# A change to a kernel

A Trainium2 kernel in Tile. Each change is traced through the code before it is run; then its result is given, and at the end why.

## The inputs

From the reference program:

~~~python
D_MODEL = 1024
BATCH = 1
SEQ = 1024
DEPTH = 1
CHUNK = 64
Q_BLOCK = 128
SB_WIDTH = D_MODEL // 2
SB_HEAD_DIM = 64
SB_HEADS = SB_WIDTH // SB_HEAD_DIM
ML_WIDTH = D_MODEL - SB_WIDTH
ML_HEADS = 4
ML_HEAD_DIM = ML_WIDTH // ML_HEADS
MIX_WIDTH = SB_WIDTH + ML_WIDTH
CONV_WIDTH = 4
IN_SIZES = (SB_WIDTH, SB_WIDTH, SB_WIDTH, 2 * ML_WIDTH, ML_WIDTH, ML_WIDTH, ML_HEADS, ML_HEADS)
IN_WIDTH = 3 * SB_WIDTH + 4 * ML_WIDTH + 2 * ML_HEADS
PEER_HEADS = 8
PEER_NKEYS = 128
PEER_EXPERTS = PEER_NKEYS * PEER_NKEYS
PEER_TOPK = 16
PEER_QDIM = 256
PEER_HALF = PEER_QDIM // 2
PEER_TOKEN_BLOCK = 128
N_MOD = 6
EPS = 1e-6
kernel_name = "hybrid_stickbreak_mlstm_peer_adaln"
_drawn_inputs = setup_inputs
def setup_inputs(seed: int = 0) -> dict:
    key = jax.random.key(seed)
    ks = jax.random.split(key, 20)
    nrm = jax.random.normal
    D = D_MODEL
    return {
        "x": nrm(ks[0], (BATCH, SEQ, D), jnp.float32),
        "c": nrm(ks[1], (BATCH, D), jnp.float32),
        "w_ada": nrm(ks[2], (DEPTH, D, N_MOD * D), jnp.float32) * (0.5 * D ** -0.5),
        "b_ada": nrm(ks[3], (DEPTH, N_MOD * D), jnp.float32) * 0.02,
        "g_norm1": 1.0 + 0.02 * nrm(ks[4], (DEPTH, D), jnp.float32),
        "w_in": nrm(ks[5], (DEPTH, D, IN_WIDTH), jnp.float32) * D ** -0.5,
        "b_igate": 0.1 * nrm(ks[6], (DEPTH, ML_HEADS), jnp.float32),
        "b_fgate": 3.0 + 3.0 * jax.random.uniform(ks[7], (DEPTH, ML_HEADS), jnp.float32),
        "conv_w": nrm(ks[8], (DEPTH, CONV_WIDTH, 2 * ML_WIDTH), jnp.float32) * CONV_WIDTH ** -0.5,
        "g_q_sb": 1.0 + 0.02 * nrm(ks[9], (DEPTH, SB_HEAD_DIM), jnp.float32),
        "g_k_sb": 1.0 + 0.02 * nrm(ks[10], (DEPTH, SB_HEAD_DIM), jnp.float32),
        "g_out_sb": 1.0 + 0.02 * nrm(ks[11], (DEPTH, SB_HEADS, SB_HEAD_DIM), jnp.float32),
        "g_out_ml": 1.0 + 0.02 * nrm(ks[12], (DEPTH, ML_HEADS, ML_HEAD_DIM), jnp.float32),
        "w_out": nrm(ks[13], (DEPTH, MIX_WIDTH, D), jnp.float32) * MIX_WIDTH ** -0.5,
        "g_norm2": 1.0 + 0.02 * nrm(ks[14], (DEPTH, D), jnp.float32),
        "w_q_peer": nrm(ks[15], (DEPTH, D, PEER_HEADS * PEER_QDIM), jnp.float32) * D ** -0.5,
        "sub_keys": nrm(ks[16], (DEPTH, PEER_HEADS, 2, PEER_NKEYS, PEER_HALF), jnp.float32) * PEER_HALF ** -0.5,
        "expert_u": nrm(ks[17], (DEPTH, PEER_EXPERTS, D), jnp.float32) * D ** -0.5,
        "expert_v": nrm(ks[18], (DEPTH, PEER_EXPERTS, D), jnp.float32),
    }
def setup_inputs(seed=0):
    import zlib
    import numpy as np
    out = dict(_drawn_inputs(seed))
    spreads = {}
    factors = {'g_norm1': 4.454,
     'b_igate': 200.0,
     'g_q_sb': 7.626,
     'g_k_sb': 7.393,
     'g_out_sb': 50.415,
     'g_out_ml': 81.545,
     'g_norm2': 15.128}
    for name, (base, spread) in spreads.items():
        noise = np.random.default_rng([zlib.crc32(name.encode()), seed]).standard_normal(out[name].shape)
        drawn = base * np.exp(spread * noise) if base else spread * noise
        out[name] = __import__('jax').numpy.asarray(drawn.astype(out[name].dtype))
    for name, factor in factors.items():
        out[name] = (out[name] * factor).astype(out[name].dtype)
    return out
~~~

## The kernel

This version passes the check below. Parts that the changes do not touch are left out, as marked.

~~~python
from contextlib import ExitStack
from itertools import islice
import concourse.bass as bass
import concourse.tile as tile
from concourse import mybir
from concourse.masks import make_identity
F32 = mybir.dt.float32
F32R = mybir.dt.float32r
BF16 = mybir.dt.bfloat16
I32 = mybir.dt.int32
U32 = mybir.dt.uint32
AF = mybir.ActivationFunctionType
ALU = mybir.AluOpType
AX = mybir.AxisListType
P = 128
S = 1024
D = 1024
KB = D // P
H = 512
NT = S // P
ND = 640
G = S - ND
# ... lines 23 to 40 stand in the diff
CNT = [16, 8, 5, 4, 3, 2, 2, 2] + [1] * 8
START = [sum(CNT[:r]) for r in range(17)]
NCAND = START[16]
def woven(*parts):
    live = [[g, 0, n] for g, n in parts]
    while live:
        x = min(live, key=lambda x: x[1] / x[2])
        step = next(x[0], live)
        if step is live:
            live.remove(x)
        else:
            x[1] += step or 1
            yield step
def weave(*parts):
    run(woven(*parts))
def chain(*gs):
    for g in gs:
        yield from g
def weighed(g, weight):
    for _ in g:
        yield weight
def urgent(tc, g, by):
    end = object()
    while True:
        with tc.high_priority(by):
            step = next(g, end)
        if step is end:
            return
        yield step
def run(g):
    for _ in g:
        pass
class Kernel:
    def __init__(self, ctx, tc, a, outs, dbg=None):
        self.ctx, self.tc, self.nc, self.a, self.outs, self.dbg = ctx, tc, tc.nc, a, outs, dbg
    def split(self, src, hi, lo, hi_eng="s", lo_eng="v"):
        nc = self.nc
        if hi_eng == "s":
            nc.scalar.copy(hi, src)
        else:
            nc.vector.tensor_copy(hi, src)
        e = nc.vector if lo_eng == "v" else nc.gpsimd
        e.tensor_sub(lo, src, hi.bitcast(F32))
    def mm3(self, out, sh, sl, mh, ml, start, stop, skip=False):
        mm = self.nc.tensor.matmul
        mm(out, sh, mh, start=start, stop=False, skip_group_check=skip)
        mm(out, sh, ml, start=False, stop=False, skip_group_check=skip)
        mm(out, sl, mh, start=False, stop=stop, skip_group_check=skip)
    def mm(self, out, st, mv, start, stop, skip=False):
# ... lines 90 to 93 left out
    def dump(self, name, ap, sl=None):
        if self.dbg and name in self.dbg:
            dst = self.dbg[name]
            self.nc.sync.dma_start(dst if sl is None else dst[sl], ap)
# ... lines 98 to 130 left out
        for n, shape in (("g1c", [P, KB]), ("g2c", [P, KB]), ("b_ada_c", [P, 48]), ("gq", [P, 1]), ("gk", [P, 1]),
                         ("gsb", [P, 4]), ("gml", [P, 4]), ("convT", [P, KB, 4]), ("bif", [P, 1])):
# ... lines 133 to 173 left out
    def sigmoid(self, out, x, t, mul=False):
# ... lines 175 to 177 left out
        nc.scalar.activation(t, t, AF.Ln, bias=1.0)
        nc.vector.scalar_tensor_tensor(out=t, in0=x, scalar=0.0, in1=t, op0=ALU.min, op1=ALU.subtract)
        if mul:
            nc.scalar.activation(t, t, AF.Exp)
# ... lines 182 to 193 stand in the diff
        nc.vector.tensor_mul(y, y, t)
        return y
    def weights(self, src, name, pool=None):
        w = pool or self.wp
        wh = w.tile([P, KB, 128], F32R, tag="wh", name=f"wh{name}", bufs=2)
        wl = w.tile([P, KB, 128], F32R, tag="wl", name=f"wl{name}", bufs=2)
        for q in range(4):
            ks = slice(2 * q, 2 * q + 2)
            wf = w.tile([P, 2, 128], F32, tag="wf", name=f"wf{name}_{q}", bufs=3)
            self.nc.sync.dma_start(wf, src[:, ks])
            self.split(wf, wh[:, ks], wl[:, ks], "s", "g")
        return wh, wl
    def start(self, hp, st):
        nc, a, pp = self.nc, self.a, self.pp
        xs = st.tile([P, KB, S], F32, tag="xs", name="xs")
        self.hh = hp.tile([P, KB, S], F32R, tag="hh", name="hh")
        self.hl = hp.tile([P, KB, S], F32R, tag="hl", name="hl")
        for f in range(2):
            fs = slice(f * H, f * H + H)
            ms = pp.tile([P, H], F32, tag="z", name=f"msx{f}")
            for k in range(KB):
                nc.sync.dma_start(xs[:, k, fs], a["xT"][:, k, fs])
                sq = st.tile([P, H], F32, tag="sq", name=f"sqx{f}_{k}", bufs=3)
# ... lines 217 to 243 left out
    def feat(self, nb, name, pool=None, tag="mm"):
        wh, wl = self.weights(self.a["w_in"][nb], name, pool)
        for f in range(2):
            fs = slice(f * H, f * H + H)
            ps = self.pp.tile([P, H], F32, tag=tag, name=f"ip{name}_{f}")
# ... lines 249 to 253 left out
        return [w.tile([P, H], F32R, tag=tag + x, name=f"{tag}{x}{name}", bufs=2) for x in "hl"]
# ... lines 255 to 262 left out
    def proj_sb(self, p):
        nc, w, pp = self.nc, self.wk, self.pp
        kv = []
        for isk in (1, 0):
            qk = self.parts("qk"[isk], f"s{p}")
            for f, ps in self.feat(isk * 4 + p, f"{'qk'[isk]}{p}", tag="mm" if p else "Cy"[isk]):
                nm = f"{'qk'[isk]}{p}_{f}"
                sq = w.tile([P, H], F32, tag="sq", name=f"sq{nm}", bufs=1)
                nc.scalar.activation(sq, ps, AF.Square)
                q = w.tile([P, H], F32, tag="kst", name=f"n{nm}", bufs=4)
                nc.scalar.copy(q, ps)
                ms = pp.tile([P, H], F32, tag="mm" if p else "z", name=f"ms{nm}")
# ... lines 275 to 284 left out
    def proj_v(self, nb, name, v, dst):
        nc, w = self.nc, self.wk
        for f, ps in self.feat(nb, name):
            t = w.tile([P, H], F32, tag="kst", name=f"{name}_{f}", bufs=4)
            nc.scalar.copy(t, ps)
            tp = self.pp.tile([P, H], F32, tag="mm", name=f"t{name}_{f}")
# ... lines 291 to 293 left out
            t = w.tile([P, H], F32, tag="kst", name=f"d{name}_{f}", bufs=4)
# ... lines 295 to 299 left out
    def proj_ml(self, h):
        nc, w = self.nc, self.wk
        kv = []
        for isk in (1, 0):
            b = 4 * isk + h
            tail = None
            hi, lo = self.parts("qk"[isk], f"m{h}")
            kv += [hi, lo]
            for f, ps in self.feat(12 + b, f"c{b}"):
                fs = slice(f * H, f * H + H)
                cr = w.tile([P, H + 3], F32, tag="cr", name=f"craw{b}_{f}", bufs=2)
                if f:
                    nc.vector.tensor_copy(cr[:, 0:3], tail)
                else:
                    nc.vector.memset(cr[:, 0:3], 0.0)
                nc.scalar.copy(cr[:, 3:], ps)
                tail = cr[:, H : H + 3]
                ca = w.tile([P, H], F32, tag="kst", name=f"cacc{b}_{f}", bufs=4)
                nc.scalar.activation(ca, cr[:, 0:H], AF.Copy, scale=self.convT[:, b, 0:1])
                for i in range(1, 4):
                    nc.vector.scalar_tensor_tensor(out=ca, in0=cr[:, i : i + H], scalar=self.convT[:, b, i : i + 1],
                                                   in1=ca, op0=ALU.mult, op1=ALU.add)
                t = w.tile([P, H], F32, tag="kst", name=f"csig{b}_{f}", bufs=4)
                self.sigmoid(ca, ca, t, 128.0 ** -0.5 if isk else 1.0)
                self.keep(ca, f, (hi, lo), self.kvm_d[h] if isk else None, self.qm_d[h])
                yield
        v = self.parts("v", f"m{h}")
        yield from self.proj_v(20 + h, f"vm{h}", v, self.kvm_d[h])
        self.kv["m", h] = kv + [x.rearrange("p (i n) -> p i n", n=P) for x in v]
    def proj_o(self, h):
        nc, w = self.nc, self.wk
        for f, ps in self.feat(24 + h, f"o{h}"):
            o = w.tile([P, H], F32, tag="kst", name=f"o{h}_{f}", bufs=4)
            t = w.tile([P, H], F32, tag="kst", name=f"osig{h}_{f}", bufs=4)
# ... lines 334 to 338 left out
        for f, ps in self.feat(28, "g", pool):
            self.nc.scalar.activation(self.graw[:, f * H : f * H + H], ps[0:36], AF.Identity, bias=self.bif[0:36, 0:1])
    def gates(self):
        nc, w, pp, c = self.nc, self.wk, self.pp, self.cp
        sel = w.tile([4, 4, P], F32, tag="sq", name="sel", bufs=1)
# ... lines 344 to 383 left out
        for T in range(1, NT):
# ... lines 385 to 391 left out
    def stick_step(self, c, j, k, q, v):
        nc, w, pp = self.nc, self.ak, self.pp
        mm = nc.tensor.matmul
        t0, width, q0, C, Y, name = c
        nb = (t0 + width) // P
        nm = f"{name}_{j}"
        off = max(0, j * P - t0)
        n = width - off
        diag, first, last = j * P >= t0, j == nb - 1, j == 0
        z = [pp.tile([P, H], F32, tag="z", name=f"z{nm}_{e}")[:, :n] for e in range(2)]
        ts = slice(q0 + off, q0 + width)
# ... lines 403 to 420 left out
        Cl = C[:, :, off:]
        mm(Cl, self.tri_r, Lh, start=first, stop=False, skip_group_check=True)
        mm(Cl, self.tri_r, Ll, start=False, stop=True, skip_group_check=True)
        W = new("W", 2 if len(v) == 2 else 3)
        nc.vector.tensor_sub(W, zs, Cl)
        if not last:
            mm(Cl, self.cot_r, Lh, start=False, stop=False, skip_group_check=True)
            mm(Cl, self.cot_r, Ll, start=False, stop=True, skip_group_check=True)
        nc.scalar.activation(W, W, AF.Exp)
        parts = [W]
        if len(v) == 2:
# ... lines 432 to 473 stand in the diff
        got = {}
        def get(j):
            if j not in got:
                got[j] = self.ak.tile([P, 2, P], F32, tag=f"kvr{nm[0]}", name=f"kvr{nm}_{j}", bufs=4)
                self.nc.sync.dma_start(got[j], src[:, j])
            return [(got[j][:, x],) for x in range(2)]
        return get
# ... lines 481 to 488 stand in the diff
        if f:
            q = self.load_q(self.qm_d[h][:, t0 - H : t0 - H + n], nmh, n)
            kv = self.stream(self.kvm_d[h], nmh)
            both = pp.tile([P, 2, 256], F32, tag="mm", name=f"nd{nmh}")
            N, dn = both[:, 0, :n], both[:, 1, :n]
        else:
            kh, kl, qh, ql, vh, vl = self.kv["m", h]
            q = qh, ql
            kv = lambda j: [(kh[:, j * P : (j + 1) * P], kl[:, j * P : (j + 1) * P]), (vh[:, j], vl[:, j])]
            N, dn = [pp.tile([P, H], F32, tag="y", name=f"{x}{nmh}")[:, :n] for x in ("num", "den")]
# ... lines 499 to 501 left out
        for j in range(nb):
# ... lines 503 to 506 left out
            first, last = j == 0, j == nb - 1
# ... lines 508 to 522 left out
            if f:
                v = [new(f"v{x}", f"v{x}{nm}", 2, F32R)[:, 0:P] for x in "hl"]
                self.split(k_v[1][0], *v, "s", "g")
            self.mm3(N[:, live], *v, ph[:, live], pl[:, live], first, last, f)
            nc.tensor.matmul(dn[:, live], self.ones_r, ph[:, live], start=first and not f, stop=False, skip_group_check=f)
            nc.tensor.matmul(dn[:, live], self.ones_r, pl[:, live], start=False, stop=last, skip_group_check=f)
            yield
        enm = new("Wh", f"enm{nmh}")[:, :n]
        nc.sync.dma_start(enm, self.enm_d[h, fs].partition_broadcast(P))
        d = new("W", f"d{nmh}")[:, :n]
        nc.scalar.activation(d, dn, AF.Abs)
        nc.vector.tensor_max(d, d, enm)
        nc.scalar.activation(d, d, AF.Ln)
# ... lines 536 to 575 stand in the diff
                nc.scalar.activation(acc, x1, AF.Square)
# ... lines 577 to 593 stand in the diff
            sh = self.mod[:, 24 + k : 25 + k]
            self.shifted(u, sh, h2[0][:, k], h2[1][:, k])
# ... lines 596 to 609 stand in the diff
    def to_tokens(self, i, src, dst, w):
        nc = self.nc
        nm = f"{dst.name}_{i}"
        tp = self.pp.tile([P, H], F32, tag="mm", name=f"tp{nm}")
        for q in range(4):
            nc.tensor.transpose(tp[:, q * P : (q + 1) * P], src[:, q * P : (q + 1) * P], self.ident)
        tk = w.tile([P, H], F32, tag="rq", name=f"tk{nm}", bufs=2)
        nc.scalar.copy(tk, tp)
# ... lines 618 to 641 stand in the diff
                yield 11
    def best(self, src, top, ix, tag, nm, w):
        v = self.nc.vector
        n = src[0].shape[-1]
        tiles = range(len(src))
        rest = [w.tile([P, n], F32, tag=tag, name=f"{tag}{nm}_{i}", bufs=4) for i in tiles]
        for i in tiles:
            v.max(out=top[i][:, 0:8], in_=src[i])
        for i in tiles:
            v.max_index(ix[i][:, 0:8], top[i][:, 0:8], src[i])
        for i in tiles:
            v.match_replace(out=rest[i], in_to_replace=top[i][:, 0:8], in_values=src[i], imm_value=NEG)
        for i in tiles:
            v.max(out=top[i][:, 8:16], in_=rest[i])
        for i in tiles:
# ... lines 657 to 663 stand in the diff
        ixf = new("ixf", 2, 16)
        v.tensor_copy(ixf, tix)
        i1, i2 = ixf[:, :, 0], ixf[:, :, 1]
        cand = new("cand", NCAND)
        for q in range(5):
            n = CNT[q]
            v.tensor_tensor(out=cand[:, :, START[q] : START[q] + n], in0=s1[:, :, q : q + 1].to_broadcast([P, nt, n]),
                            in1=s2[:, :, 0:n], op=ALU.add)
        v.tensor_tensor(out=cand[:, :, START[5] : START[8]].rearrange("p h (a b) -> p h a b", b=2),
                        in0=s1[:, :, 5:8].unsqueeze(3).to_broadcast([P, nt, 3, 2]),
# ... lines 674 to 678 left out
        tiles = range(nt)
        self.best([cand[:, i] for i in tiles], [bs[:, i] for i in tiles], [bp[:, i] for i in tiles], "mr2", nm, w)
        pos = new("pos", 16, dt=BF16)
# ... lines 682 to 698 left out
        v.tensor_sub(pos, pos, stf)
        e2 = dX
        self.lookup(pos, 1, ALU.is_equal, i2, e2, nm, w)
# ... lines 702 to 711 stand in the diff
        v.tensor_reduce(out=sm, in_=g, axis=AX.X, op=ALU.add)
        v.reciprocal(sm, sm)
        v.tensor_tensor(out=g, in0=g, in1=sm.to_broadcast([P, nt, 16]), op=ALU.mult)
    def lookup(self, pos, row, op, val, out, nm, w):
        nc, v = self.nc, self.nc.vector
        bc = [P, pos.shape[1], 16, 16]
# ... lines 718 to 724 stand in the diff
        nc, a, g = self.nc, self.a, self.gp
        half = T == NH
        n = HALF if half else P
        ns = NSEL * n // P
        h2 = g.tile([P, D], F32, tag="gh2", name=f"gh2_{T}", bufs=1)
        nc.sync.dma_start(h2[0:n], self.h2_d[0:n, T])
        idx = self.idx[:, T].rearrange("p h k -> p (h k)")
        gate = self.gate[:, T].rearrange("p h k -> p (h k)")
        if half:
            nc.sync.dma_start(h2[n:P], self.h2_d[0:n, T])
            ix = g.tile([P, NSEL], I32, tag="gix", name="gix", bufs=1)
            gt = g.tile([P, NSEL], F32, tag="ggt", name="ggt", bufs=1)
            for dst, src in ((ix, idx), (gt, gate)):
                nc.vector.tensor_copy(dst[0:n, 0:ns], src[0:n, 0:ns])
                nc.sync.dma_start(dst[n:P, 0:ns], src[0:n, ns:NSEL])
# ... lines 740 to 746 stand in the diff
                                           accum_out=A[:, k : k + 1])
            yield G_STEP
        self.gelu(A, A)
        nc.vector.tensor_mul(A, A, gate)
# ... lines 751 to 768 stand in the diff
        nc.sync.dma_start(self.outs[0][T * P : T * P + n, :], y[0:n])
    def gelu(self, out, x):
        self.nc.scalar.activation(out, x, AF.Gelu)
    def gathers(self):
        for T in ([NH] if HALF else []) + list(range(NH)):
# ... lines 774 to 788 stand in the diff
        for hf in range(0 if T else (P - ND0) // TB, P // TB):
            st = wb.tile([P, P, TB], F32, tag="wst", name=f"wst{T}_{hf}", bufs=2)
            for q in range(TB // 4):
                ts = slice(TB * hf + 4 * q, TB * hf + 4 * q + 4)
                nm = f"{T}_{hf}_{q}"
                o1 = wb.tile([P, P, 4], BF16, tag="wo1", name=f"wo1_{nm}", bufs=4)
                nc.vector.tensor_tensor(out=o1, in0=self.iota_b, in1=i1[:, ts].unsqueeze(1).to_broadcast([P, P, 4]),
                                        op=ALU.is_equal)
                o2 = wb.tile([P, 4, P], F32, tag="wo2", name=f"wo2_{nm}", bufs=4)
                if q % 8 in ACT_HOT:
                    for t in range(4):
                        nc.scalar.activation(o2[:, t], self.iota, AF.Abs, bias=i2n[:, ts.start + t : ts.start + t + 1])
                    nc.scalar.activation(o2, o2, AF.Relu, scale=-1.0, bias=1.0)
                else:
                    nc.vector.tensor_tensor(out=o2, in0=self.iota.unsqueeze(1).to_broadcast([P, 4, P]),
                                            in1=i2g[:, 0, ts].unsqueeze(2).to_broadcast([P, 4, P]), op=ALU.is_equal)
# ... lines 805 to 811 stand in the diff
                yield 1.8
# ... lines 813 to 819 stand in the diff
        for b in range(NB):
            uf = dn.tile([P, KB, P], F32, tag="uf", name=f"uf{b}", bufs=2)
            nc.sync.dma_start(uf, a["UT"][b])
            uh = dn.tile([P, KB, P], F32R, tag="uh", name=f"uh{b}", bufs=2)
            ul = dn.tile([P, KB, P], F32R, tag="ul", name=f"ul{b}", bufs=2)
            self.split(uf, uh, ul, "s", "g")
            vf = dn.tile([P, D], F32, tag="vf", name=f"vf{b}", bufs=1)
            nc.sync.dma_start(vf, a["V"][b * P : (b + 1) * P, :])
            vh = dn.tile([P, D], F32R, tag="vh", name=f"vh{b}", bufs=GB + 1)
            vl = dn.tile([P, D], F32R, tag="vl", name=f"vl{b}", bufs=GB + 1)
            self.split(vf, vh, vl, "s", "g")
            if b % BB == 0:
                wt = dn.tile([P, ND // TB, BB, TB], F32, tag="dw", name=f"dw{b}", bufs=2)
                nc.sync.dma_start(wt, self.w_d[:, :, b : b + BB].rearrange("g i b t -> i g b t"))
# ... lines 834 to 842 stand in the diff
            gh = dn.tile([P, ND], F32R, tag="dgh", name=f"dgh{b}", bufs=GB + 1)
            gl = dn.tile([P, ND], F32R, tag="dgl", name=f"dgl{b}", bufs=GB + 1)
            self.split(g, gh, gl)
            held.append((vh, vl, gh, gl))
            yield 6
            while len(held) > GB or (held and b == NB - 1):
                self.dense_out(yr, y, held[:GB], b <= GB, b == NB - 1 and len(held) <= GB)
                yield 6 * len(held[:GB])
                held = held[GB:]
        for i in range(KB):
            x1 = dn.tile([P, ND], F32, tag="dg", name=f"dx1_{i}", bufs=3)
            nc.sync.dma_start(x1, self.x1_d[i][:, G:])
            for ys, cs in ((yr[i // 2][:, i % 2], slice(0, NR)), (y[:, i], slice(NR, ND))):
                nc.vector.scalar_tensor_tensor(out=x1[:, cs], in0=ys, scalar=self.mod[:, 40 + i : 41 + i], in1=x1[:, cs],
                                               op0=ALU.mult, op1=ALU.add)
            nc.sync.dma_start(self.outs[1][i * P : (i + 1) * P, :], x1)
    def dense_out(self, yr, y, held, first, last):
        nc = self.nc
        for i in range(KB):
# ... lines 862 to 865 left out
            ps = self.pp.tile([P, H], F32, tag="mm", name=f"dy{i}")[:, : ND - NR]
            for q, (vh, vl, gh, gl) in enumerate(held):
                self.mm3(ps, vh[:, ds], vl[:, ds], gh[:, NR:], gl[:, NR:], q == 0, q == len(held) - 1)
            if first:
                nc.vector.tensor_copy(y[:, i], ps)
            else:
                nc.vector.tensor_add(y[:, i], y[:, i], ps)
    def build(self):
        tc, nc, ctx, a = self.tc, self.nc, self.ctx, self.a
        self.consts()
# ... lines 876 to 882 stand in the diff
        self.x1t_d, self.h2_d = dr.tile([P, 4, D], F32, name="x1t_d"), dr.tile([P, 4, D], F32, name="h2_d")
        self.h2e_d = tiles("h2e_d", KB, [P, ND0])
        self.dm_d, self.enm_d = dr.tile([4, S], F32, name="dm_d"), dr.tile([4, S], F32, name="enm_d")
        self.g2_d = dr.tile([D], F32, name="g2_d")
        self.w_d = dr.tile([ND // TB, P, NB, TB], F32, name="w_d")
        self.pp = pool("ps", 2, space=bass.MemoryType.PSUM)
        self.kv = {}
        with ExitStack() as st:
            open_ = lambda n: st.enter_context(tc.tile_pool(name=n, bufs=1, reuse_waits="tile"))
# ... lines 892 to 898 left out
            self.wp, hp = open_("wp"), open_("hp")
            with tc.tile_pool(name="st", bufs=1, reuse_waits="tile") as self.wk:
                self.start(hp, self.wk)
                self.gates_in(self.wk)
            self.wk = self.ak = open_("wk")
            run(self.proj_sb(0))
# ... lines 905 to 911 stand in the diff
                    weave((chain(*map(self.proj_o, range(4))), 8), (self.mlstm(h, 0), 5), (rest, 1))
        run_in = lambda name, side="left": tc.tile_pool(name=name, bufs=1, side=side, reuse_waits="tile")
        sel = ctx.enter_context(run_in("selp"))
        self.i1 = sel.tile([P, 5, 8, 16], F32, tag="i1", name="i1")
        self.i2 = sel.tile([P, 5, 8, 16], F32, tag="i2", name="i2")
# ... lines 917 to 945 stand in the diff
    return np.concatenate([got[0], got[1].T]).reshape(1, S, D)
def layouts(inputs):
    import numpy as np
# ... lines 949 to 952 left out
    def blocks(w):
        k, n = w.shape
# ... lines 955 to 996 left out
~~~

## The check

Each version is built for the chip and then run in the instruction-level simulator with its race detector on. The run must end, and the outputs must be finite and agree with the reference within bounds. A version can fail by a data race, a semaphore race, a deadlock, NaN or inf, wrong values, a read of memory that it has not written, or a refusal by the build. The simulator fills memory that was never written with NaN and refuses most reads of bytes that still belong to an earlier tile. Tile gives a tile its slot at its first write; tiles of one tag take their slots in the order in which the code first writes them, while other ready work may be reordered; a deadlock over slots is found when the kernel is built.

## Change 1, to the kernel above

~~~diff
--- before.py
+++ after.py
@@ -23,18 +23,21 @@
 NH = G // P
 HALF = G % P
 ND0 = ND - H
-GRP = [(0, ND // 2), (ND // 2, ND // 2)]
+GROUPS = [(0, 512), (512, 256), (768, 256)]
+GRP = [(0, ND - 256), (ND - 256, 256)]
 NR = 256
-UNITS = [(0, 4), (4, 2), (6, 2)]
 TB = 32
 BB = 4
 Y_STEP = 2.5
 Y_BY = 500
 G_STEP = 1.0
-G_FIRST = 60
+X_W = 300
+G_C = (40, 40, 20)
 ACT_HOT = (1, 3, 5, 7)
 NB = 128
 GB = 2
+GU = 4
+SC_TAG = ("mm", "mm", "y")
 EPS = 1e-6
 NEG = -1e30
 NSEL = 128
@@ -182,12 +185,12 @@
             nc.vector.scalar_tensor_tensor(out=out, in0=t, scalar=float(mul), in1=x, op0=ALU.mult, op1=ALU.mult)
         else:
             nc.scalar.activation(out, t, AF.Exp)
-    def rsqrt_wide(self, ms, tag, n=H, pool=None):
+    def rsqrt_wide(self, ms, tag, n=H, pool=None, width=H):
         nc, w = self.nc, pool or self.wk
-        y = w.tile([P, H], F32, tag="rw_y", name=f"rwy{tag}", bufs=2)[:, :n]
+        y = w.tile([P, width], F32, tag="rw_y", name=f"rwy{tag}", bufs=2)[:, :n]
         nc.scalar.activation(y, ms, AF.Ln, bias=self.eps[:, 0:1])
         nc.scalar.activation(y, y, AF.Exp, scale=-0.5)
-        t = w.tile([P, H], F32, tag="rw_t", name=f"rwt{tag}", bufs=1)[:, :n]
+        t = w.tile([P, width], F32, tag="rw_t", name=f"rwt{tag}", bufs=1)[:, :n]
         nc.scalar.activation(t, y, AF.Square)
         nc.vector.scalar_tensor_tensor(out=t, in0=ms, scalar=self.eps[:, 0:1], in1=t, op0=ALU.add, op1=ALU.mult)
         nc.vector.tensor_scalar(out=t, in0=t, scalar1=-0.5, scalar2=1.5, op0=ALU.mult, op1=ALU.add)
@@ -432,42 +435,57 @@
             parts = [new("Wh", 2, F32R), new("Wl", 2, F32R)]
             self.split(W, *parts, "v", "g")
         self.mm(Y[:, :, off:], v, parts, first, last, True)
-    def stick(self, p, u):
-        nc, w, pp = self.nc, self.ak, self.pp
-        s0 = u * H
-        y = w.tile([P, H], F32, tag="yo", name=f"ysb{p}_{u}", bufs=1)
-        if u:
-            q = self.load_q(self.qs_d[p], f"s{p}", H)
-            kv = self.stream(self.kvs_d[p], f"s{p}")
-        else:
-            kh, kl, qh, ql, vh, vl = self.kv["s", p]
-            q = qh, ql
-            kv = lambda j: [(kh[:, j * P : (j + 1) * P], kl[:, j * P : (j + 1) * P]), (vh[:, j], vl[:, j])]
+    def stick(self, p):
+        kh, kl, qh, ql, vh, vl = self.kv["s", p]
+        y = self.ak.tile([P, H], F32, tag="yo", name=f"ysb{p}_0", bufs=1)
         runs = []
-        for t0 in (s0 + 256, s0):
-            C, Y = [pp.tile([P, 2, 256], F32, tag=t, name=f"{t}{p}_{t0}") for t in "Cy"]
-            runs.append((t0, 256, t0 - s0, C, Y, f"{p}_{t0}"))
-        for j in range(4 * u + 3, -1, -1):
-            k, v = kv(j)
+        for t0 in (256, 0):
+            C, Y = [self.pp.tile([P, 2, 256], F32, tag=t, name=f"{t}{p}_{t0}") for t in "Cy"]
+            runs.append((t0, 256, t0, C, Y, f"{p}_{t0}"))
+        for j in range(3, -1, -1):
+            js = slice(j * P, (j + 1) * P)
             for c in runs:
                 if j * P < c[0] + c[1]:
-                    self.stick_step(c, j, k, q, v)
+                    self.stick_step(c, j, (kh[:, js], kl[:, js]), (qh, ql), (vh[:, j], vl[:, j]))
                     yield
-        for t0, n, c0, _, Y, _ in runs:
-            for e in range(2):
-                es = slice(64 * e, 64 * e + 64)
-                nc.scalar.copy(y[es, c0 : c0 + n], Y[es, e])
-        sq = w.tile([P, H], F32, tag="sq", name=f"sqy{p}_{u}", bufs=1)
+        for c in runs:
+            self.stick_out(c, y)
+        self.stick_norm(p, 0, y)
+        yield
+    def sticks(self, pairs, u):
+        t0, n = GROUPS[u]
+        runs = []
+        for p in pairs:
+            C, Y = [self.pp.tile([P, 2, 256], F32, tag=t, name=f"{t}{p}_{t0}") for t in "Cy"]
+            q = self.load_q(self.qs_d[p][:, t0 - H : t0 - H + n], f"s{p}_{u}", n)
+            runs.append(((t0, n, 0, C, Y, f"{p}_{t0}"), q, self.stream(self.kvs_d[p], f"s{p}_{u}")))
+        for j in range((t0 + n) // P - 1, -1, -1):
+            for c, q, kv in runs:
+                k, v = kv(j)
+                self.stick_step(c, j, k, q, v)
+                yield
+        for p, (c, _, _) in zip(pairs, runs):
+            y = self.ak.tile([P, n], F32, tag="yo", name=f"ysb{p}_{u}", bufs=1)
+            self.stick_out(c, y)
+            self.stick_norm(p, u, y)
+            yield
+    def stick_out(self, c, y):
+        _, n, c0, _, Y, _ = c
+        for e in range(2):
+            es = slice(64 * e, 64 * e + 64)
+            self.nc.scalar.copy(y[es, c0 : c0 + n], Y[es, e])
+    def stick_norm(self, p, u, y):
+        nc, w = self.nc, self.ak
+        t0, n = GROUPS[u]
+        sq = w.tile([P, n], F32, tag="sq", name=f"sqy{p}_{u}", bufs=1)
         nc.scalar.activation(sq, y, AF.Square)
-        ms = pp.tile([P, H], F32, tag="z", name=f"msy{p}_{u}")
+        ms = self.pp.tile([P, H], F32, tag="z", name=f"msy{p}_{u}")[:, :n]
         nc.tensor.matmul(ms, self.mean64, sq, start=True, stop=True)
-        r = self.rsqrt_wide(ms, f"y{p}_{u}", H, w)
+        r = self.rsqrt_wide(ms, f"y{p}_{u}", n, w, n)
         nc.vector.scalar_tensor_tensor(out=y, in0=y, scalar=self.gsb[:, p : p + 1], in1=r, op0=ALU.mult, op1=ALU.mult)
-        self.dump("ysb", y, (slice(p * P, (p + 1) * P), slice(s0, s0 + H)))
         nc.sync.dma_start(self.mix_d[u][p], y)
-        yield
     def load_q(self, src, nm, n):
-        q = self.ak.tile([P, n], F32, tag=f"q{n}", name=f"qr{nm}", bufs=2)
+        q = self.ak.tile([P, n], F32, tag=f"q{nm[0]}", name=f"qr{nm}", bufs=3)
         self.nc.sync.dma_start(q, src)
         return (q,)
     def stream(self, src, nm):
@@ -481,8 +499,8 @@
     def mlstm(self, h, u):
         nc, w, pp = self.nc, self.ak, self.pp
         f = u > 0
-        t0, n = UNITS[u][0] * P, UNITS[u][1] * P
-        q0 = 0 if f else t0
+        t0, n = GROUPS[u]
+        q0 = 0
         fs = slice(t0, t0 + n)
         nb = (t0 + n) // P
         nmh = f"m{h}_{u}"
@@ -536,40 +554,40 @@
         nc.scalar.activation(d, d, AF.Exp, scale=-1.0)
         y = new("Wl", f"yml{nmh}")[:, :n]
         nc.vector.tensor_mul(y, N, d)
-        sq = w.tile([P, H], F32, tag="sq", name=f"sqm{nmh}", bufs=1)[:, :n]
+        sq = w.tile([P, n], F32, tag="sq", name=f"sqm{nmh}", bufs=1)
         nc.scalar.activation(sq, y, AF.Square)
         ms = pp.tile([P, H], F32, tag="z", name=f"ms{nmh}")[:, :n]
         nc.tensor.matmul(ms, self.mean128, sq, start=True, stop=True)
-        r = self.rsqrt_wide(ms, nmh, n, w)
+        r = self.rsqrt_wide(ms, nmh, n, w, n)
         nc.vector.scalar_tensor_tensor(out=y, in0=y, scalar=self.gml[:, h : h + 1], in1=r, op0=ALU.mult, op1=ALU.mult)
-        nc.sync.dma_start(self.mix_d[f][4 + h][:, t0 - f * H : t0 - f * H + n], y)
+        nc.sync.dma_start(self.mix_d[u][4 + h], y)
         yield
     def out_proj(self, f, w):
         nc, a, pp = self.nc, self.a, self.pp
-        gl = slice(f * H, f * H + H)
-        mx = [(self.dh if f else w).tile([P, KB, H], F32R, tag=f"big{x}", name=f"mx{x}{f}", bufs=1) for x in "hl"]
+        t0, n = GROUPS[f]
+        gl = slice(t0, t0 + n)
+        mx = [w.tile([P, KB, n], F32R, tag=f"big{x}", name=f"mx{x}{f}", bufs=1) for x in "hl"]
         for k in range(KB):
-            v = w.tile([P, H], F32, tag="kst", name=f"mx{f}_{k}", bufs=4)
+            v = w.tile([P, n], F32, tag="kst", name=f"mx{f}_{k}", bufs=4)
             nc.sync.dma_start(v, self.mix_d[f][k])
             if k >= 4:
-                o = w.tile([P, H], F32, tag="rq", name=f"mo{f}_{k}", bufs=2)
+                o = w.tile([P, n], F32, tag="rq", name=f"mo{f}_{k}", bufs=2)
                 nc.sync.dma_start(o, self.o_d[k - 4][:, gl])
                 nc.vector.tensor_mul(v, v, o)
             self.split(v, mx[0][:, k], mx[1][:, k], "s", "v")
         yield 7
-        acc = w.tile([P, H], F32, tag="acc", name=f"acc{f}", bufs=1)
+        acc = w.tile([P, n], F32, tag="acc", name=f"acc{f}", bufs=1)
         for i in range(KB):
             wt = self.weights(a["w_out"][i], f"wo{f}_{i}", w)
-            ps = pp.tile([P, H], F32, tag="mm", name=f"op{f}_{i}")
+            ps = pp.tile([P, H], F32, tag="mm", name=f"op{f}_{i}")[:, :n]
             self.product(ps, wt, mx)
-            x1 = w.tile([P, H], F32, tag="kst", name=f"xr{f}_{i}", bufs=4)
+            x1 = w.tile([P, n], F32, tag="kst", name=f"xr{f}_{i}", bufs=4)
             nc.sync.dma_start(x1, a["xT"][:, i, gl])
             nc.vector.scalar_tensor_tensor(out=x1, in0=ps, scalar=self.mod[:, 16 + i : 17 + i], in1=x1, op0=ALU.mult,
                                            op1=ALU.add)
             nc.sync.dma_start(self.x1_d[i][:, gl], x1)
-            self.dump("x1T", x1, (slice(i * P, (i + 1) * P), gl))
             if i:
-                sq = w.tile([P, H], F32, tag="sq", name=f"sqh{f}_{i}", bufs=1)
+                sq = w.tile([P, n], F32, tag="sq", name=f"sqh{f}_{i}", bufs=1)
                 nc.scalar.activation(sq, x1, AF.Square)
                 nc.gpsimd.tensor_add(acc, acc, sq)
             else:
@@ -577,17 +595,15 @@
             if not f:
                 self.to_tokens(i, x1, self.x1t_d, w)
             yield 6
-        ms = pp.tile([P, H], F32, tag="mm", name=f"msh{f}")
+        ms = pp.tile([P, H], F32, tag="mm", name=f"msh{f}")[:, :n]
         nc.tensor.matmul(ms, self.mean1024, acc, start=True, stop=True)
-        r = self.rsqrt_wide(ms, f"h{f}", H, w)
+        r = self.rsqrt_wide(ms, f"h{f}", n, w, n)
         if f:
-            h2 = [self.dh.tile([P, KB, ND], F32R, tag=f"big{x}", name=f"dh{x}", bufs=1) for x in "hl"]
-            self.dhh, self.dhl = h2
-            h2 = [x[:, :, ND0:] for x in h2]
+            h2 = self.h2[f]
         else:
-            h2 = [w.tile([P, KB, H], F32R, tag=f"big{x}", name=f"h2{x}", bufs=1) for x in "hl"]
+            h2 = [w.tile([P, KB, n], F32R, tag=f"big{x}", name=f"h2{x}", bufs=1) for x in "hl"]
         for k in range(KB):
-            u = w.tile([P, H], F32, tag="kst", name=f"h2{f}_{k}", bufs=4)
+            u = w.tile([P, n], F32, tag="kst", name=f"h2{f}_{k}", bufs=4)
             nc.sync.dma_start(u, self.x1_d[k][:, gl])
             nc.vector.scalar_tensor_tensor(out=u, in0=u, scalar=self.scol2[:, k : k + 1], in1=r, op0=ALU.mult,
                                            op1=ALU.mult)
@@ -596,14 +612,15 @@
             if not f:
                 nc.vector.tensor_scalar(out=u, in0=u, scalar1=sh, scalar2=None, op0=ALU.add)
                 self.to_tokens(k, u, self.h2_d, w)
-                if ND0:
-                    nc.sync.dma_start(self.h2e_d[k], u[:, G:])
-            elif ND0:
-                e = w.tile([P, ND0], F32, tag="h2e", name=f"h2e{k}", bufs=2)
-                nc.sync.dma_start(e, self.h2e_d[k])
-                self.split(e, self.dhh[:, k, 0:ND0], self.dhl[:, k, 0:ND0], "s", "g")
+                nc.sync.dma_start(self.h2e_d[k], u[:, G:])
             yield 5
         self.h2[f] = h2
+    def early(self, w):
+        for k in range(KB):
+            e = w.tile([P, ND0], F32, tag="sk", name=f"h2e{k}", bufs=2)
+            self.nc.sync.dma_start(e, self.h2e_d[k])
+            self.split(e, self.da[0][:, k, 0:ND0], self.da[1][:, k, 0:ND0], "s", "g")
+        yield 5
     def product(self, ps, wt, x):
         for k in range(KB):
             self.mm3(ps, wt[0][:, k], wt[1][:, k], x[0][:, k], x[1][:, k], k == 0, k == KB - 1)
@@ -618,24 +635,26 @@
         nc.sync.dma_start(dst[:, :, i * P : (i + 1) * P], tk.rearrange("p (q n) -> p q n", n=P))
     def route(self, f, w):
         nc, a, pp = self.nc, self.a, self.pp
+        n = GROUPS[f][1]
+        nt = n // P
         for hp in range(16):
             if hp % 2 == 0:
-                top = w.tile([P, 4, 2, 16], F32, tag="top", name=f"top{f}_{hp}", bufs=2)
-                tix = w.tile([P, 4, 2, 16], U32, tag="tix", name=f"tix{f}_{hp}", bufs=2)
+                top = w.tile([P, nt, 2, 16], F32, tag="top", name=f"top{f}_{hp}", bufs=2)
+                tix = w.tile([P, nt, 2, 16], U32, tag="tix", name=f"tix{f}_{hp}", bufs=2)
             nm = f"{f}_{hp}"
             wt = self.weights(a["w_q"][hp], f"wq{f}_{hp}", w)
             sk = w.tile([P, P], F32, tag="sk", name=f"sk{nm}", bufs=2)
             nc.sync.dma_start(sk, a["skT"][:, hp])
-            ps = pp.tile([P, H], F32, tag="mm", name=f"pq{nm}")
+            ps = pp.tile([P, H], F32, tag="mm", name=f"pq{nm}")[:, :n]
             self.product(ps, wt, self.h2[f])
-            q = w.tile([P, H], F32, tag="rq", name=f"rq{nm}", bufs=2)
+            q = w.tile([P, n], F32, tag="rq", name=f"rq{nm}", bufs=2)
             nc.scalar.copy(q, ps)
-            sc = pp.tile([P, H], F32, tag="mm", name=f"sc{nm}")
-            for i in range(4):
+            sc = pp.tile([P, H], F32, tag=SC_TAG[f], name=f"sc{nm}")
+            for i in range(nt):
                 ts = slice(i * P, (i + 1) * P)
                 nc.tensor.matmul(sc[:, ts], q[:, ts], sk, start=True, stop=True)
-            self.best([sc[:, i * P : (i + 1) * P] for i in range(4)], [top[:, i, hp % 2] for i in range(4)],
-                      [tix[:, i, hp % 2] for i in range(4)], "mr", nm, w)
+            self.best([sc[:, i * P : (i + 1) * P] for i in range(nt)], [top[:, i, hp % 2] for i in range(nt)],
+                      [tix[:, i, hp % 2] for i in range(nt)], "mr", nm, w)
             yield 9
             if hp % 2:
                 self.level2(f, hp // 2, top, tix, w)
@@ -657,7 +676,7 @@
             v.max_index(ix[i][:, 8:16], top[i][:, 8:16], rest[i])
     def level2(self, f, h, top, tix, w):
         nc, v = self.nc, self.nc.vector
-        nt = 4
+        nt = GROUPS[f][1] // P
         nm = f"{f}_{h}"
         new = lambda t, *shape, dt=F32: w.tile([P, nt, *shape], dt, tag=t, name=f"{t}{nm}", bufs=1)
         s1, s2 = top[:, :, 0], top[:, :, 1]
@@ -702,10 +721,11 @@
         if not f:
             v.scalar_tensor_tensor(out=xs, in0=e1, scalar=2.0, in1=e2, op0=ALU.mult, op1=ALU.add)
             v.tensor_copy(self.idx[:, :, h], xs)
-        src, dst = (slice(0, 4), slice(1, 5)) if f else (slice(3, 4), slice(0, 1))
+        src, dst = (slice(0, 2), slice(2 * f - 1, 2 * f + 1)) if f else (slice(3, 4), slice(0, 1))
         v.tensor_copy(self.i2[:, dst, h], e2[:, src])
         v.tensor_scalar(out=self.i1[:, dst, h], in0=e1[:, src], scalar1=1.0 / 64, scalar2=None, op0=ALU.mult)
-        g = self.gate[:, 4 * f : 4 * f + 4, h]
+        T0 = GROUPS[f][0] // P
+        g = self.gate[:, T0 : T0 + nt, h]
         v.tensor_tensor(out=g, in0=bs, in1=bs[:, :, 0:1].to_broadcast([P, nt, 16]), op=ALU.subtract)
         nc.scalar.activation(g, g, AF.Exp)
         sm = new("sm", 1)
@@ -718,7 +738,11 @@
         hit = w.tile(bc, BF16, tag="hit", name=f"hit{nm}_{row}", bufs=1)
         v.tensor_tensor(out=hit, in0=pos.unsqueeze(2).to_broadcast(bc),
                         in1=self.rows[:, row].unsqueeze(1).to_broadcast(bc), op=op)
-        big = w.tile(bc, F32, tag="big", name=f"big{nm}_{row}", bufs=1)
+        if self.gp:
+            big = self.gp.tile([P, D], F32, tag="gu", name=f"big{nm}_{row}", bufs=GU)
+            big = big[:, : pos.shape[1] * 256].rearrange("p (t q k) -> p t q k", q=16, k=16)
+        else:
+            big = w.tile(bc, F32, tag="big", name=f"big{nm}_{row}", bufs=1)
         nc.gpsimd.tensor_tensor(out=big, in0=hit, in1=val.unsqueeze(3).to_broadcast(bc), op=ALU.mult)
         v.tensor_reduce(out=out, in_=big.rearrange("p t q k -> p t k q"), axis=AX.X, op=ALU.add)
     def gather(self, T):
@@ -740,7 +764,7 @@
             idx, gate = ix[:, 0:ns], gt[:, 0:ns]
         A = g.tile([P, NSEL], F32, tag="gA", name=f"gA{T}", bufs=2)[:, 0:ns]
         for k in range(ns):
-            u = g.tile([P, D], F32, tag="gu", name=f"gu{T}_{k}", bufs=4)
+            u = g.tile([P, D], F32, tag="gu", name=f"gu{T}_{k}", bufs=GU)
             nc.gpsimd.indirect_dma_start(out=u, out_offset=None, in_=a["U"],
                                          in_offset=bass.IndirectOffsetOnAxis(ap=idx[:, k : k + 1], axis=0))
             nc.vector.scalar_tensor_tensor(out=u, in0=u, scalar=1.0, in1=h2, op0=ALU.mult, op1=ALU.mult,
@@ -751,18 +775,18 @@
         y = g.tile([P, D], F32, tag="gy", name=f"gy{T}", bufs=1)
         nc.vector.memset(y, 0.0)
         for k in range(ns):
-            vv = g.tile([P, D], F32, tag="gu", name=f"gv{T}_{k}", bufs=4)
+            vv = g.tile([P, D], F32, tag="gu", name=f"gv{T}_{k}", bufs=GU)
             nc.gpsimd.indirect_dma_start(out=vv, out_offset=None, in_=a["V"],
                                          in_offset=bass.IndirectOffsetOnAxis(ap=idx[:, k : k + 1], axis=0))
             nc.vector.scalar_tensor_tensor(out=y, in0=vv, scalar=A[:, k : k + 1], in1=y, op0=ALU.mult, op1=ALU.add)
             yield G_STEP
-        x1 = g.tile([P, D], F32, tag="gu", name=f"gx1_{T}", bufs=4)
+        x1 = g.tile([P, D], F32, tag="gu", name=f"gx1_{T}", bufs=GU)
         if half:
             nc.sync.dma_start(x1[0:n], y[n:P])
             nc.vector.tensor_add(y[0:n], y[0:n], x1[0:n])
-            x1 = g.tile([P, D], F32, tag="gu", name=f"gx2_{T}", bufs=4)
+            x1 = g.tile([P, D], F32, tag="gu", name=f"gx2_{T}", bufs=GU)
         nc.sync.dma_start(x1[0:n], self.x1t_d[0:n, T])
-        g2 = g.tile([P, D], F32, tag="gu", name=f"g2_{T}", bufs=4)
+        g2 = g.tile([P, D], F32, tag="gu", name=f"g2_{T}", bufs=GU)
         nc.sync.dma_start(g2[0:n], self.g2_d.partition_broadcast(n))
         nc.vector.tensor_mul(y[0:n], y[0:n], g2[0:n])
         nc.vector.tensor_add(y[0:n], y[0:n], x1[0:n])
@@ -774,15 +798,15 @@
             yield from self.gather(T)
     def wbuild(self, T, wb):
         nc, pp = self.nc, self.pp
-        tag = "z" if T else "mm"
+        tags = "zC"
         gate = self.gate[:, 3 + T]
         srcs = [x.rearrange("p h k -> p (h k)") for x in (self.i1[:, T], self.i2[:, T], gate)]
-        tp = pp.tile([P, H], F32, tag=tag, name=f"wtp{T}")
+        tp = pp.tile([P, H], F32, tag="z", name=f"wtp{T}")
         for i, src in enumerate(srcs):
             nc.tensor.transpose(tp[:, i * P : (i + 1) * P], src, self.ident)
         i1 = wb.tile([P, P], BF16, tag="wi1", name=f"wi1_{T}")
         nc.vector.tensor_copy(i1, tp[:, 0:P])
-        i2g = (self.gp if T else wb).tile([P, 2, P], F32, tag="gy" if T else "wi2", name=f"wi2_{T}", bufs=1)
+        i2g = wb.tile([P, 2, P], F32, tag="wi2", name=f"wi2_{T}", bufs=1)
         nc.vector.tensor_copy(i2g, tp[:, P : 3 * P].rearrange("p (a b) -> p a b", b=P))
         i2n = wb.tile([P, P], F32, tag="wi3", name=f"wi3_{T}")
         nc.vector.tensor_scalar(out=i2n, in0=i2g[:, 0], scalar1=-1.0, scalar2=None, op0=ALU.mult)
@@ -805,7 +829,7 @@
                 m = wb.tile([P, P, 4], F32, tag="wm", name=f"wm_{nm}", bufs=4)
                 nc.gpsimd.tensor_tensor(out=m, in0=o1, in1=i2g[:, 1, ts].unsqueeze(1).to_broadcast([P, P, 4]),
                                         op=ALU.mult)
-                ps = pp.tile([P, 4, P], F32, tag=tag, name=f"wps{nm}")
+                ps = pp.tile([P, 4, P], F32, tag=tags[q % 2], name=f"wps{nm}")
                 for t in range(4):
                     nc.tensor.matmul(ps[:, t], o2[:, t], m[:, :, t], start=True, stop=True)
                 nc.scalar.copy(st[:, :, 4 * q : 4 * q + 4], ps.rearrange("p t n -> p n t"))
@@ -813,7 +837,6 @@
             nc.sync.dma_start(self.w_d[P // TB * T + hf - (P - ND0) // TB], st)
     def dense(self, dn):
         nc, a, pp = self.nc, self.a, self.pp
-        hh, hl = self.dhh, self.dhl
         yr = [pp.tile([P, 2, NR], F32, tag="Cy"[i % 2], name=f"yr{i}") for i in range(KB // 2)]
         y = dn.tile([P, KB, ND - NR], F32, tag="dy", name="dy", bufs=1)
         held = []
@@ -834,9 +857,10 @@
             g = dn.tile([P, ND], F32, tag="dg", name=f"dg{b}", bufs=3)
             for ci, (c0, n) in enumerate(GRP):
                 cs = slice(c0, c0 + n)
+                hh, hl = (self.da, self.db)[ci]
                 ps = pp.tile([P, H], F32, tag="z", name=f"da{b}_{ci}")[:, :n]
                 for k in range(KB):
-                    self.mm3(ps, uh[:, k], ul[:, k], hh[:, k, cs], hl[:, k, cs], k == 0, k == KB - 1)
+                    self.mm3(ps, uh[:, k], ul[:, k], hh[:, k], hl[:, k], k == 0, k == KB - 1)
                 nc.scalar.activation(g[:, cs], ps, AF.Gelu)
             g3 = g.rearrange("p (g t) -> p g t", t=TB)
             nc.vector.tensor_mul(g3, g3, wt[:, :, b % BB])
@@ -876,7 +900,7 @@
         pool = lambda n, b, **kw: ctx.enter_context(tc.tile_pool(name=n, bufs=b, **kw))
         dr = pool("dr", 1, space=bass.MemoryType.DRAM)
         tiles = lambda nm, n, shape: [dr.tile(shape, F32, name=f"{nm}{i}") for i in range(n)]
-        self.o_d, self.mix_d = tiles("o_d", 4, [P, S]), [tiles(f"mix_d{f}_", KB, [P, H]) for f in range(2)]
+        self.o_d, self.mix_d = tiles("o_d", 4, [P, S]), [tiles(f"mix_d{f}_", KB, [P, g[1]]) for f, g in enumerate(GROUPS)]
         self.kvs_d, self.kvm_d = tiles("kvs_d", 4, [P, NT, 2, P]), tiles("kvm_d", 4, [P, NT, 2, P])
         self.qs_d, self.qm_d = tiles("qs_d", 4, [P, H]), tiles("qm_d", 4, [P, H])
         self.x1_d = tiles("x1_d", KB, [P, S])
@@ -905,7 +929,7 @@
             self.gates()
             rest = self.mod_rest(self.wk)
             for h in range(4):
-                weave((self.proj_ml(h), 6), (self.stick(h, 0), 7))
+                weave((self.proj_ml(h), 6), (self.stick(h), 7))
                 if h < 3:
                     weave((self.proj_sb(h + 1), 6), (self.mlstm(h, 0), 5), (islice(rest, 11), 11))
                 else:
@@ -917,29 +941,44 @@
         self.idx = sel.tile([P, 4, 8, 16], I32, tag="idx", name="idx")
         self.gate = sel.tile([P, NT, 8, 16], F32, tag="gate", name="gate")
         self.h2 = {}
-        def first():
-            with run_in("wk0") as w:
-                yield from chain(self.out_proj(0, w), self.route(0, w))
-            if ND0:
-                with run_in("wb0") as w:
-                    yield from self.wbuild(0, w)
-        def second():
+        self.gp = None
+        left = lambda n: ctx.enter_context(run_in(n))
+        def queries(u):
+            m = lambda hs: chain(*(self.mlstm(h, u) for h in hs))
+            n = sum(GROUPS[u]) // P
+            return chain(*(woven((self.sticks(hs, u), 2 * n + 2), (m(hs), 2 * n + 2)) for hs in ((0, 1), (2, 3))))
+        def later():
             with run_in("ak3", "right") as self.ak:
-                y = lambda p: (self.stick(p, 1), 15)
-                m = lambda h: (chain(self.mlstm(h, 1), self.mlstm(h, 2)), 16)
-                yield from urgent(tc, weighed(chain(woven(y(0)), *(woven(y(p), m(p - 1)) for p in (1, 2, 3)), woven(m(3))), Y_STEP), Y_BY)
-        weave((first(), 1), (second(), 1))
-        self.dh = ctx.enter_context(run_in("dh"))
-        self.gp = ctx.enter_context(run_in("gp"))
+                for u in (1, 2):
+                    yield from urgent(tc, weighed(queries(u), 1), Y_BY)
+                    yield None
+        def upto(g):
+            for x in g:
+                if x is None:
+                    return
+                yield x
+        def select(f, *more):
+            with run_in(f"wk{f}") as w:
+                for m in more:
+                    yield from m(w)
+                yield from chain(self.out_proj(f, w), self.route(f, w))
+        ys = later()
+        weave((select(0), X_W), (upto(ys), 32))
+        self.da = [left("dha").tile([P, KB, ND - 256], F32R, tag=f"da{x}", name=f"da{x}", bufs=1) for x in "hl"]
+        self.gp = left("gp")
         gathers = self.gathers()
-        def third():
-            with run_in("wk1", "right") as w:
-                yield from chain(self.out_proj(1, w), self.route(1, w))
-            with run_in("wb", "right") as w:
-                yield from chain(*(self.wbuild(T, w) for T in range(1, 5)))
-        weave((third(), 600), (islice(gathers, G_FIRST), G_FIRST * G_STEP))
+        some = lambda n: (islice(gathers, n), n)
+        self.h2[1] = [x[:, :, ND0:] for x in self.da]
+        weave((select(1, self.early), X_W), (upto(ys), 40), some(G_C[0]))
+        run(ys)
+        self.db = [left("dhb").tile([P, KB, 256], F32R, tag=f"db{x}", name=f"db{x}", bufs=1) for x in "hl"]
+        self.h2[2] = self.db
+        with run_in("wb", "right") as wb:
+            wbs = lambda *ts: chain(*(self.wbuild(T, wb) for T in ts))
+            weave((urgent(tc, select(2), Y_BY), X_W), (wbs(0, 1, 2), 96 * 1.8), some(G_C[1]))
+            weave((urgent(tc, wbs(3, 4), Y_BY), 64 * 1.8), some(G_C[2]))
         with run_in("dn", "right") as dn:
-            weave((self.dense(dn), NB * 12), (gathers, G_STEP * (2 * NSEL * G // P - G_FIRST)))
+            weave((self.dense(dn), NB * 12), (gathers, G_STEP * (2 * NSEL * NH - sum(G_C))))
 OUTS = [((S - ND, D), "float32"), ((D, ND), "float32")]
 def assemble(got):
     import numpy as np
~~~

### Trace

1. Hunks in order.
- Constants: `GROUPS` (0,512), (512,256), (768,256); `GRP` = (0,384), (384,256); `GU` = 4; `SC_TAG`; `G_C`. With ND = 640: G = 384, NH = 3, HALF = 0, ND0 = 128.
- `rsqrt_wide`: `rw_y`, `rw_t` take `width`.
- `stick` keeps group 0; new `sticks` runs two pairs at once on PSUM tags C, y; `load_q` tags `qs`/`qm`, bufs 3.
- `mlstm`: `GROUPS[u]`, `q0 = 0`, writes `mix_d[u]`.
- `out_proj`: width n, `mx` in `w`, `h2 = self.h2[f]`; new `early` fills `da[:, k, 0:128]`.
- `route`, `level2`: nt tiles, `sc` tag per group, `i1`/`i2`/`gate` slices.
- `lookup`: `big` on tag `gu` of `gp` once `self.gp` is set.
- `wbuild`: tags z and C, `i2g` in `wb`.
- `dense`: `da`, `db` per column group.
- `build`: three `mix_d` groups, new pools `dha`, `dhb`, new weaves.

2. Indices of `sticks`. u = 1: `qs_d[p][:, 0:256]`, j = 5..0, nb = 6; u = 2: `[:, 256:512]`, j = 7..0. At j = 5, off = 640 − 512 = 128, n = 128, `ts` = 128:256; at j = 0, off = 0. Yields: 2·6+2 = 14 and 2·8+2 = 18, matching `2 * n + 2`. `mlstm` has nb+1 yields per head, also 14 and 18 for two heads. Group totals 56 and 72 differ from the weave weights 32 and 40, but `woven` runs each generator until it ends, so these set only the interleave.

3. PSUM slots in `sticks`. Tags mm, z, C, y with 2 slots of one bank make 8 banks. Two runs hold two C and two y, [P,2,256] fp32 = 2 KiB each. `mlstm` with f holds one mm (`both`) at a time, heads being chained; `select` uses mm one at a time except `pq` then `sc`, and `pq` is released by `nc.scalar.copy(q, ps)` before `sc` is written. One free slot suffices for that chain.

4. Stream tags. `nm[0]` is "s" for `f"s{p}_{u}"`, so both pairs share `kvrs`, bufs 4. Each tile is read in one `stick_step` only, in allocation order, so the ring turns. `qs` bufs 3 holds two live tiles. `ysb` (bufs 1) is first written in `stick_out`, after the loop, and freed by its DMA to `mix_d`.

5. DRAM writers. `mix_d[u][p]` and `mix_d[u][4+h]` are [P, n] and written whole. `select(0)` is woven with group 1; `upto` stops at the `None`; `select(1)` is traced after all of group 1, with group 2; `select(2)` after `run(ys)`. Each `out_proj(f)` therefore follows its writers in trace order.

6. `da` and `db`. `da` is [P,8,384]: columns 0:128 from `early` (`h2e_d[k]` = `u[:, 384:]`, tokens 384..511), columns 128:384 from `out_proj(1)` through `self.h2[1]`. `db` holds tokens 768..1023. `dense` ci = 0: n = 384, `hh[:, k]` is 384 wide; ci = 1: 256 wide into `g[:, 384:640]`. `early` borrows tag `sk` at [P,128], the same shape and bufs as the later `sk` tiles.

7. Selection tables. `i1`/`i2` dst: f = 0 → 0, f = 1 → 1:3, f = 2 → 3:5. `gate`: 0:4, 4:6, 6:8. `wbuild(T)` reads `i1[:, T]` and `gate[:, 3+T]`; T = 0,1,2 need f ≤ 1, already traced; T = 3,4 follow `select(2)`. `w_d` index: (P−ND0)//TB = 0, so 4T+hf runs 0..19 of 20. `wbuild` yields 4·8 = 32 per T: 96 and 64 agree. `i2g` and `i1`, one slot each in `wb`, are reused by consecutive T only.

8. Bank y for `sc` at f = 2, and C in `wbuild`. All `sticks` tiles are finished by `run(ys)`. `dense` takes `yr` on C, y, C, y afterwards; its first writes come after the last `wps` and `sc` in trace order, whose readers wait on nothing in `dense`. `tp` and the even `wps` share z: `tp` is freed by two copies before the loop.

9. `lookup` on `gu`. At f ≥ 1, nt = 2: 512 of 1024 columns, written by gpsimd from SBUF operands `hit`, `val`, read by `tensor_reduce` over the same view. Can the ring of 4 lock? Gather tiles are each freed by the vector instruction right behind them; the slices cover steps 0..99 of gather 0, all in the U loop, so the tail with `x1`, `g2` is not interleaved. At f = 0 `self.gp` is None and nt = 4 uses `w`. Remaining steps: 768 − 100.

10. Pool order. `ctx`: `selp` opens, `wk0` opens and closes inside the first weave, `ak3` stays open on the right. The list comprehension for `self.da` calls `left("dha")` once per x, so two pools named `dha` are opened, each with one 12 KiB tile; likewise two `dhb` of 8 KiB. Each side still nests: dha, dha, gp, wk1 (closed), then `run(ys)` closes `ak3`, then dhb, dhb, wb (right), wk2. Whether a repeated pool name is accepted lies in the builder; the Trainium skill does not say.

11. Space in the second weave, per partition. `selp`: 2560+2560+2048+4096 = 11264 B. `da` 24576. `gp`: gh2 4096, gA 1024, gu 16384, gy 4096 = 25600. `wk1`: mx 16384, kst 4096, rq 2048, acc and sq 2048, wh/wl 16384, wf 3072, rw 3072, sk 1024, top/tix 1024, mr 2048, mr2 about 800, hit 1024, cand and small about 1800: near 54800. Sum near 116000. `ak3`: q 6144, kvr 8192, yo/sq/rw 5120, plus the `new` tiles of lines left out; those tiles and the constants pool are unseen, so the total cannot be closed. About 90 KiB of the 208 KiB usable, which the Trainium skill's page SBUF — State Buffer gives, remains for them. In the first weave `ak3` sits beside `wk0` with `sq`, `yo`, `rw` now half as wide.

12. Last phases. `dense`: `da` 24 KiB + `db` 16 KiB = 40 KiB, equal to the former [P,8,640] pair. Third weave: 11+40+25+55 KiB plus `wb` (wst 32, wo1 4, wo2 8, wm 8, small 2 = 54) gives 185 KiB before constants, leaving about 23 KiB for the unseen constants pool.

13. Weighing. No index, shape or missing-writer fault was found. The open points are at build: the repeated pool names, the constants beside 185 KiB, and slot order under three-way weaves. The riskiest new access is `big` on `gu` amid the gathers, closed by `v.tensor_reduce(out=out, in_=big...)` freeing it at once; next is `dense` reading `da[:, k, 0:128]`, closed by the split in `early`. The forecast is a pass, with refusal by the build as the first alternative and a slot deadlock second.

Verdict before the run: it passes the check (chance of passing: 62 in 100).

### Result

The version passed the check.

## Why change 1 passed

A near version deadlocked:

~~~text
DeadlockException: Deadlock detected!
Tile qrm0_1_5016 (needed by I-5017, InstDMACopy from kernel.py::489) is waiting for a slot of tag 'q256' of pool 'ak3' (bufs=2); all of that tag's slots are held by qrs0_1_4927, qrs1_1_4931.
Tile kvrm0_1_4_5725 (needed by I-5726, InstDMACopy from kernel.py::496) is waiting for a slot of tag 'kvrm' of pool 'ak3' (bufs=4); all of that tag's slots are held by kvrm0_1_0_5021, kvrm0_1_1_5243, kvrm0_1_2_5467, kvrm0_1_3_5632.
Tile Dm0_1_2_5471 (needed by I-5472, InstActivation from kernel.py::535) is waiting for a slot of tag 'mzs' of pool 'ak3' (bufs=2); all of that tag's slots are held by Dm0_1_0_5025, Dm0_1_1_5247.
[cut]
~~~

From that version to this one:

~~~diff
--- before.py
+++ after.py
@@ -486,5 +486,5 @@
         nc.sync.dma_start(self.mix_d[u][p], y)
     def load_q(self, src, nm, n):
-        q = self.ak.tile([P, n], F32, tag=f"q{n}", name=f"qr{nm}", bufs=2)
+        q = self.ak.tile([P, n], F32, tag=f"q{nm[0]}", name=f"qr{nm}", bufs=3)
         self.nc.sync.dma_start(q, src)
         return (q,)
~~~

The tightest place is the query tile in `load_q`. In `queries(u)` the two pairs of `sticks` and one `mlstm` head are woven in pool `ak3`. `sticks` loads both of its tiles before its j loop, `q = self.load_q(self.qs_d[p][:, t0 - H : t0 - H + n], ...)`, and reads them in every `stick_step` down to j = 0. `mlstm` loads a third. Three query tiles are live together, each with n = 256.

In the near version `tag=f"q{n}"` gave all three the tag `q256` with `bufs=2`. The message names this: `qrm0_1` waits while `qrs0_1` and `qrs1_1` hold both slots. Those slots are freed only after the last `stick_step`, and the later stick steps are traced behind `mlstm` steps that need `qrm0_1`; the link closing the cycle is likely there, the message being cut. The `kvrm` and `mzs` waits likely follow from the stalled head.

The rule comes from the code and the message: tiles of one tag live at once must not outnumber its slots. `tag=f"q{nm[0]}"` splits them into `qs` (two live) and `qm` (one at a time, heads chained), each with `bufs=3`. Before the change one `stick` and one `mlstm` held at most one tile each, under `q512` and `q256`. Either edit alone: not run.

On a chip. No chip run of this version is shown, and a pass in the simulator leaves that open.

The trace in hindsight. Step 4 decided it: "`qs` bufs 3 holds two live tiles". It did not count `qm` or note that the tag split keeps the `mlstm` tile off those slots, and step 13 ranked `big` on `gu` as riskiest instead of this place. One figure is loose: step 11's "About 90 KiB" is what remains before the 19 KiB of `ak3` tiles that the step itself lists; for the unseen tiles and the constants about 75 KiB remain. Steps 11 and 12 rested on left-out lines (the `new` tiles, the constants pool), and step 10 left the repeated pool names to the builder. The pass settles these for the build: `dha` and `dhb` opened twice are accepted, the space fits, and the three-way weaves find their slots.

To carry over. When a change runs more streams at once in one weave and narrows their tiles to one width, evaluate each computed tag such as `f"q{n}"` for every caller. Then count the tiles held across a whole loop against that tag's `bufs`.
